# A change to a kernel

A Trainium2 kernel in Tile for eight cores. Each change is traced through the code before it is run; then its result is given, and at the end why.

## The inputs

From the reference program:

~~~python
D_MODEL = 1024
BATCH = 1
SEQ = 512
DEPTH = 1
CHUNK = 64
Q_BLOCK = 128
FOX_HEADS = 8
FOX_HEAD_DIM = 64
FOX_WIDTH = FOX_HEADS * FOX_HEAD_DIM
MLSTM_HEADS = 4
MLSTM_INNER = D_MODEL
MLSTM_V_DIM = MLSTM_INNER // MLSTM_HEADS
MLSTM_QK_DIM = MLSTM_V_DIM // 2
CONV_WIDTH = 4
D_FF = -(-(8 * D_MODEL) // (3 * 256)) * 256
FOX_FORGET_BIAS = 3.0
MLSTM_FORGET_BIAS = 3.0
LN_EPS = 1e-5
IN_SPLITS = (FOX_WIDTH, FOX_WIDTH, FOX_WIDTH, FOX_HEADS,
             MLSTM_INNER, MLSTM_INNER, MLSTM_HEADS, MLSTM_HEADS, MLSTM_INNER,
             D_MODEL, D_MODEL)
D_IN = sum(IN_SPLITS)
kernel_name = "hybrid_fox_mlstm_adaln_deepnorm_block"
_first_inputs = setup_float32
_narrow_inputs = setup_float32
~~~

## The kernel

This version passes the check below. Parts that the changes do not touch are left out, as marked.

~~~python
from concourse import mybir
import concourse.bass as bass
from concourse.libnrt import PhysicalAddress, get_dma_mask_from_physical, logical_to_physical_core_id
from concourse.kernels.custom_comms.operand import DstId, remote_transfer
BF = mybir.dt.bfloat16
F32 = mybir.dt.float32
AF = mybir.ActivationFunctionType
OP = mybir.AluOpType
AX = mybir.AxisListType
ET = mybir.EngineType
G = [list(range(8))]
ALPHA = 2.0 ** 0.25
EPS = 1e-5
C_FQ, C_FK, C_FV, C_FF = 0, 512, 1024, 1536
C_MU, C_MV, C_MI, C_MF, C_MO = 1544, 2568, 3592, 3596, 3600
C_GA, C_GB = 4624, 5648
def input_shard_spec():
    a = ("core_a", "core_b", "hbm")
    h = ("core_a", "core_b")
    return {
# ... lines 21 to 28 stand in the diff
        "w_pa": (None, None, a),
        "w_ffn_down": (None, a, None),
    }
def kernel(tc, ins, outs):
    nc = tc.nc
    SP, ACT, DVE, PE, PL = nc.sync, nc.scalar, nc.vector, nc.tensor, nc.gpsimd
    ds = bass.ds
    with tc.sbuf_pool(name="sb", bufs=1) as p, tc.psum_pool(name="ps", bufs=1) as pp:
        def T(name, shape, dt=BF, tag=None):
            return p.tile(shape, dt, name=name, tag=tag or name)
        def B(name, dt=F32):
            return pp.tile([128, 512], dt, name=name, tag="b", bufs=8)
        def after(inst, on):
# ... lines 42 to 54 stand in the diff
        oall = T("oall", [128, 2, 8, 256])
# ... lines 56 to 64 stand in the diff
                i = names.index(nm)
# ... lines 66 to 94 stand in the diff
            PL.memset(ident[:], 0.0)
            PL.affine_select(out=ident[:], in_=ident[:], compare_op=OP.not_equal, fill=1.0, base=0,
                             pattern=[[-1, 128]], channel_multiplier=1)
            identf = T("identf", [128, 128], F32)
            PL.memset(identf[:], 0.0)
            PL.affine_select(out=identf[:], in_=identf[:], compare_op=OP.not_equal, fill=1.0, base=0,
# ... lines 101 to 103 left out
            PL.memset(wn[:, :, 192:194], 0.0)
            warm = T("warm", [1, 1], F32)
            DVE.memset(warm[:], 0.0)
            nhalf = T("nhalf", [128, 4], F32)
            DVE.memset(nhalf[:], -0.5)
            onesf = T("onesf", [128, 128], F32)
            DVE.memset(onesf[:], 1.0)
            zeros = T("zeros", [128, 512])
# ... lines 112 to 119 stand in the diff
            DVE.memset(self_[:], 0.0)
            rows = T("rows", [40, 128])
            DVE.memset(rows[:], 0.0)
# ... lines 123 to 145 stand in the diff
                for i, src in enumerate(srcs):
                    DVE.bn_stats(st[:, 6 * i:6 * i + 6], src)
                DVE.tensor_copy(st[0:64, w:2 * w], st[64:128, 0:w])
                DVE.tensor_copy(st[64:128, w:2 * w], st[0:64, 0:w])
                mv = T("mv" + nm, [128, 2], F32)
# ... lines 151 to 159 stand in the diff
            ACT.activation(sc_th[:], cT[:], AF.Tanh, scale=0.5)
            cs1 = T("cs1", [128, 1], F32)
# ... lines 162 to 169 stand in the diff
                for j in range(n):
                    PE.matmul(ps[:, j:j + 1], lhsT=wada[:, 128 * (lo + j):128 * (lo + j + 1)], rhs=cs[:],
                              start=True, stop=True)
                part = T(f"modp{lo}", [128, n], F32)
                ACT.copy(part[:], ps[:, 0:n])
                return part
            def mod_sum(lo, n, allp):
                mod = T(f"mod{lo}", [128, n], F32)
                DVE.tensor_reduce(mod[:], allp[:].rearrange("p r f -> p f r"), axis=AX.X, op=OP.add)
                DVE.tensor_tensor(out=mod[:], in0=mod[:], in1=badaT[:, lo:lo + n], op=OP.add)
                return mod
            def norm_gather(src, mv, rs, nm, names2, mid=None):
# ... lines 182 to 187 left out
                for i, (lo, hi) in enumerate(((0, 128), (128, 512))):
                    ps = B("psT" + nm, BF)
                    for j in range(lo, hi, 128):
                        PE.transpose(ps[:, j - lo:j - lo + 128], n_[:, j:j + 128], ident[:])
                    last = (ACT.copy if i else DVE.tensor_copy)(nT[:, lo:hi], ps[:, 0:hi - lo])
                    if i == 0 and mid:
                        mid()
                    waits.append(exch(names2[i], nT[:, lo:hi], **AG))
                return waits, last
            psb = B("psbada")
            PE.matmul(psb[:, 0:48], lhsT=bada[:], rhs=ident[0:48, 0:48], start=True, stop=True)
            ACT.copy(badaT[:], psb[:, 0:48])
# ... lines 200 to 205 stand in the diff
            w_h[1]()
            tri = T("tri", [128, 128])
            PL.memset(tri[:], 1.0)
            PL.affine_select(out=tri[:], in_=tri[:], compare_op=OP.is_ge, fill=0.0, base=0,
                             pattern=[[1, 128]], channel_multiplier=-1)
            maskneg = T("maskneg", [128, 128])
            PL.memset(maskneg[:], 0.0)
            PL.affine_select(out=maskneg[:], in_=maskneg[:], compare_op=OP.is_ge, fill=-1e30, base=0,
                             pattern=[[-1, 128]], channel_multiplier=1)
            qaug = T("qaug", [128, 512])
            PL.memset(qaug[64:128, :], 1.0)
            wqk = oall[:, 0, :, 0:128]
# ... lines 218 to 332 stand in the diff
                      start=True, stop=False, skip_group_check=True)
            for q in range(2):
                for s_ in (1, 2, 3):
                    PE.matmul(nF[:, :, s_:4], lhsT=ones[:, 0:128], rhs=nh[:, q, :, 0:4 - s_], start=False,
# ... lines 337 to 349 stand in the diff
            DVE.tensor_copy(nFs[:], psC[:, 4:8])
            psr = B("psrow")
# ... lines 352 to 408 stand in the diff
                ps = psS[i] = B("psS")
                w = 128 * (i + 1)
                PE.matmul(ps[:, w - 128:w], lhsT=ident[:], rhs=maskneg[:], start=True, stop=False, skip_group_check=True)
                PE.matmul(ps[:, 0:w], lhsT=qaug[:, 128 * i:w], rhs=kaug[:, 0:w], start=False, stop=True,
                          skip_group_check=True)
            nm = T("nm", [128, 4], F32)
            sm = T("sm", [128, 4], F32)
            rc = T("rc", [128, 4], F32)
            def fox_max(i):
                DVE.tensor_reduce(nm[:, i:i + 1], psS[i][:, 0:128 * (i + 1)], axis=AX.X, op=OP.max, negate=True)
# ... lines 419 to 425 left out
            def nat_mm(t):
                psns[t] = B(f"psnat{t}")
                PE.matmul(psns[t][:, 0:NW], lhsT=ones[:, 0:128], rhs=brn[:, 0:NW], start=True, stop=False)
                for k in range(8):
                    PE.matmul(psns[t][:, 0:NW], lhsT=hT[:, k, 128 * t:128 * t + 128], rhs=wn[:, k, :],
                              start=False, stop=k == 7)
            W = [T(f"W{j}", [128, 512 - 128 * j]) for j in range(4)]
            psST = [None] * 4
            def st_mm(j):
                w = 512 - 128 * j
                ps = B("psST")
                PE.matmul(ps[:, 0:w], lhsT=mkT[:, 128 * j:128 * j + 128], rhs=mqT[:, 128 * j:512], start=True, stop=True)
# ... lines 438 to 448 stand in the diff
            fox_exp(3)
            nat_mm(1)
            fox_S(2)
            ACT.copy(nat[:, 1, :], psns[1][:, 0:194])
            fox_max(2)
            fox_exp(2)
            nat_mm(2)
            fox_S(1)
            ACT.copy(nat[:, 2, :], psns[2][:, 0:194])
# ... lines 458 to 461 left out
            ACT.copy(nat[:, 3, :], psns[3][:, 0:194])
            fox_max(0)
            DVE.tensor_reduce(ecol[:], mdg[:], axis=AX.X, op=OP.add)
            DVE.tensor_tensor(out=ecol[:], in0=nFs[:], in1=ecol[:], op=OP.subtract)
# ... lines 466 to 469 left out
            psN, psD = B("psN"), B("psD")
            for i in range(4):
                for j in range(i + 1):
# ... lines 473 to 485 stand in the diff
                w = 512 - 128 * j
                for i in range(j, 4):
                    PE.transpose(ps[:, 128 * (i - j):128 * (i - j) + 128], P[i][:, 128 * j:128 * j + 128], ident[:])
                (ACT.copy if j % 2 == 0 else DVE.tensor_copy)(PT[j][:], ps[:, 0:w])
            rden = T("rden", [128, 4], F32)
            rd2 = T("rd2", [128, 4], F32)
            DVE.scalar_tensor_tensor(out=rden[:], in0=psD[:, 0:4], scalar=-1.0, in1=ecol[:], op0=OP.mult, op1=OP.max)
            DVE.tensor_tensor(out=rden[:], in0=psD[:, 0:4], in1=rden[:], op=OP.max)
            for i in (1, 0):
# ... lines 495 to 500 stand in the diff
                for k in range(8):
                    PE.matmul(psmo[:, 128 * t:128 * t + 128], lhsT=hT[:, k, 128 * t:128 * t + 128], rhs=wmo[:, k, :],
                              start=False, stop=k == 7)
            mth = T("mth", [128, 512])
            ACT.activation(mth[:], psmo[:], AF.Tanh, scale=0.5)
            w_hs()
            hb = T("hb", [128, 2], F32)
            DVE.tensor_scalar(out=hb[:], in0=bcol[:, 2:4], scalar1=0.5, scalar2=None, op0=OP.mult)
            ghalf = T("ghalf", [128, 128])
            DVE.tensor_scalar(out=ghalf[:], in0=mhg[:], scalar1=0.5, scalar2=None, op0=OP.mult)
            gth = [T("gth0", [128, 512]), T("gth1", [128, 512])]
            def gate_mm(gi, wg):
                ps = B("psg")
                for k in range(8):
                    PE.matmul(ps[:], lhsT=wg[:, k, :], rhs=hT[:, k, :], start=k == 0, stop=k == 7)
                ACT.activation(gth[gi][:], ps[:], AF.Tanh, scale=0.5, bias=hb[:, gi:gi + 1])
            gs = T("gs", [128, 4, 128])
            def gs_op(t):
                DVE.scalar_tensor_tensor(out=gs[:, t, :], in0=mth[:, 128 * t:128 * t + 128], scalar=1.0, in1=ghalf[:],
# ... lines 520 to 525 stand in the diff
                    PE.matmul(psO[0:64, 128 * i:128 * i + 128], lhsT=nat[:, j, 128:192],
# ... lines 527 to 569 stand in the diff
            for b_ in range(4):
                PE.matmul(psya[:], lhsT=wpa[:, b_, :], rhs=atta[:, b_, :], start=b_ == 0, stop=b_ == 3)
# ... lines 572 to 577 stand in the diff
            wo = T("wo", [128, 8, 1024])
            wov = ins["w_out"][0].rearrange("(k p) f -> p k f", p=128)
            def halves(name, src):
                t_ = T(name, [128, 512])
                for hh in range(2):
                    SP.dma_start(out=t_[64 * hh:64 * hh + 64, :],
                                 in_=src[0:1, 512 * hh:512 * hh + 512].broadcast_to([64, 512]))
                return t_
            for q in range(4):
                d_ = SP.dma_start(out=wo[:, 2 * q:2 * q + 2, :], in_=wov[:, 2 * q:2 * q + 2, :])
                if q == 0:
                    after(d_, n_ready)
                if q == 2:
                    after(d_, hm_ready)
            l1g = halves("l1g", ins["ln1_g"])
            l1b = halves("l1b", ins["ln1_b"])
            SP.dma_start(out=wada[:, 3072:6144], in_=ins["w_ada"][0][:, 3072:6144])
            wf = T("wf", [128, 8, 704])
            wfv = ins["w_ffn_in"][0].rearrange("(k p) f -> p k f", p=128)
            SP.dma_start(out=wf[:, :, 0:352], in_=wfv[:, :, ds(pid * 352, 352)])
            SP.dma_start(out=wf[:, :, 352:704], in_=wfv[:, :, ds(pid * 352 + 2816, 352)])
            wd = T("wd", [128, 3, 1024], tag="D")
# ... lines 600 to 618 stand in the diff
                    for k in range(4):
                        PE.matmul(ps[:, 128 * k:128 * k + 128],
                                  lhsT=gcol[:, 4 * q + k:4 * q + k + 1].to_broadcast([128, 128]), rhs=ident[:],
                                  start=True, stop=True)
                    ACT.copy(out[:, 512 * q:512 * q + 512], ps[:])
            for hf in range(2):
                for r in range(4):
                    for k in range(8):
                        rr = 4 * hf + r
                        PE.matmul(psy[hf][:, 64 * r:64 * r + 64], lhsT=wpb[:, k, 128 * rr:128 * rr + 128],
                                  rhs=hma[:, k, :], start=k == 0, stop=k == 7)
# ... lines 630 to 677 left out
            warmup(13)
            pso = [B("pso0"), B("pso1")]
            for q in range(2):
                for a_ in range(2):
                    PE.matmul(pso[q][:, 0:256], lhsT=al[:, a_, :], rhs=x1[:, 256 * q:256 * q + 256], start=a_ == 0,
# ... lines 683 to 688 stand in the diff
            l2g = halves("l2g", ins["ln2_g"])
            l2b = halves("l2b", ins["ln2_b"])
            DVE.tensor_scalar(out=badaT[:, 32:40], in0=badaT[:, 32:40], scalar1=1.0, scalar2=None, op0=OP.add)
            mod3 = mod_sum(24, 24, moda3)
            g2h = T("g2h", [128, 8])
            DVE.tensor_copy(g2h[:], mod3[:, 16:24])
            g2bc = T("g2bc", [128, 1024])
            bcast_row(g2h, g2bc)
# ... lines 697 to 703 stand in the diff
                i_ = h2A[0][:, :, 0, h, :] if j == 0 else h2A[1][:, :, j - 1, h, :]
                DVE.tensor_scalar(out=hT2[:, k, :].rearrange("p (t r q) -> p r t q", t=4, r=8),
                                  in0=i_.rearrange("p r (t q) -> p r t q", t=4),
                                  scalar1=mod3[:, 8 + k:9 + k], scalar2=mod3[:, k:k + 1], op0=OP.mult, op1=OP.add)
# ... lines 708 to 711 left out
            for k in range(3):
                m = MS[k][1]
                DVE.tensor_tensor(out=wd[0:m, k, :], in0=wd[0:m, k, :], in1=g2bc[0:m, :], op=OP.mult)
# ... lines 715 to 733 left out
            def down_mm(ps, c, tp, ks):
                for k in ks:
                    for t in (2 * tp, 2 * tp + 1):
                        m = MS[k][1]
                        PE.matmul(ps[:, 256 * (t % 2):256 * (t % 2) + 256], lhsT=hid[0:m, k, 128 * t:128 * t + 128],
                                  rhs=wd[0:m, k, 256 * c:256 * c + 256], start=k == 0 and t % 2 == 0, stop=k == 2,
                                  skip_group_check=True)
            CS = ((0, 0), (1, 0), (0, 1), (1, 1))
            for c, (hf, q) in enumerate(CS):
# ... lines 743 to 747 left out
                for tp in range(2):
                    down_mm(pss[tp], cw, tp, (2,) if c == 0 else (0, 1, 2))
                    (ACT.copy if tp else DVE.tensor_copy)(part[:, c, 2 * tp:2 * tp + 2, :].rearrange("p t f -> p (t f)"),
                                                          pss[tp][:])
                r_waits.append(exch(f"r{c}", part[:, c], rearrange="R (S q) t f -> S (R q) t f", sizes={"S": 8}))
            for w_ in r_waits:
                w_()
            for c, (hf, q) in enumerate(CS):
                for t in range(4):
                    PE.matmul(pso[q][64 * hf:64 * hf + 64, 0:256], lhsT=rsel[:, 64 * t:64 * t + 64], rhs=recv[:, c, t, :],
# ... lines 758 to 775 stand in the diff
                (SP if hf else ACT).dma_start(out=ov[:, :, 512 * hf + 256 * i:512 * hf + 256 * i + 256],
                                              in_=oall[64 * hf:64 * hf + 64, i])
~~~

## The check

Each version is built for the chip and then run in the instruction-level simulator with its race detector on. The run must end, and the outputs must be finite and agree with the reference within bounds. A version can fail by a data race, a semaphore race, a deadlock, NaN or inf, wrong values, a read of memory that it has not written, or a refusal by the build. The simulator fills memory that was never written with NaN and refuses most reads of bytes that still belong to an earlier tile. Tile gives a tile its slot at its first write; tiles of one tag take their slots in the order in which the code first writes them, while other ready work may be reordered; a deadlock over slots is found when the kernel is built. The race detector takes semaphore waits and drains, with what follows from them, as order. Queue order serves between TensorE's matmuls and transposes, except in the row-tile case below; on another engine it does not order a compute instruction's write after an earlier compute instruction's read, whatever the distance. It also counts as data races, when nothing orders them, two engines on one PSUM bank and 32-partition quadrant, reads included; two matmuls from different row tiles of one tiling mode into one bank and quadrant; and two Pool instructions in which different Q7 cores both read or both write the same 16 partitions, the cores being counted from each operand's start partition. A wait on an engine's compute instruction covers its earlier compute instructions. Most reads of SBUF or PSUM bytes last written under another tensor's name are refused, padding included.

## Change 1, to the kernel above

~~~diff
--- before.py
+++ after.py
@@ -21,8 +21,8 @@
         "x": (None, a, None),
         "c": (None, a),
         "w_ada": (None, a, None),
-        "conv_w": (None, None, h),
-        "conv_b": (None, h),
+        "conv_w": (None, None, a),
+        "conv_b": (None, a),
         "w_mq": (None, h, None, None),
         "w_mk": (None, h, None, None),
         "mh_norm_g": (None, a),
@@ -42,13 +42,14 @@
             tc.add_manual_dep(inst.ins, on.ins.name,
                               mybir.DependencyInfo(mybir.DependencyClass.Sync, mybir.DependencyReason.DATA),
                               reason="load behind an exchange")
+        ux = T("ux", [128, 512])
         moda1 = T("moda1", [128, 8, 16], F32)
         moda2 = T("moda2", [128, 8, 8], F32)
         moda3 = T("moda3", [128, 8, 24], F32)
         hA = [T(f"hA{i}", [128, 8, n, 2, 64]) for i, n in ((0, 1), (1, 3))]
         gA = [T(f"gA{i}", [128, 8, 64]) for i in range(2)]
         atta = T("atta", [128, 4, 512])
-        hsa = T("hsa", [128, 8, 8], F32)
+        hsa = T("hsa", [128, 2, 24], F32)
         hma = T("hma", [128, 8, 64])
         h2A = [T(f"h2A{i}", [128, 8, n, 2, 64]) for i, n in ((0, 1), (1, 3))]
         recv = T("recv", [128, 4, 4, 256])
@@ -56,9 +57,9 @@
         def fl(t):
             return t[:].rearrange("p r j h t -> p r (j h t)")
         rdst = [recv[:, c] for c in range(4)]
-        names = ["moda1", "h0", "h1", "ga", "gb", "att", "hs", "hm", "moda2", "moda3", "h20", "h21", "r0", "r1", "r2", "r3", "o0", "o1"]
-        dests = [moda1[:], fl(hA[0]), fl(hA[1]), gA[0][:], gA[1][:], atta[:], hsa[:], hma[:], moda2[:], moda3[:],
-                 fl(h2A[0]), fl(h2A[1])] + rdst + [oall[:, 0], oall[:, 1]]
+        names = ["moda1", "h0", "h1", "ga", "gb", "att", "hs", "hm", "moda2", "moda3", "h20", "h21", "r0", "r1", "r2", "r3", "o0", "o1", "u"]
+        dests = [moda1[:], fl(hA[0]), fl(hA[1]), gA[0][:], gA[1][:], atta[:], hsa[:, 1], hma[:], moda2[:], moda3[:],
+                 fl(h2A[0]), fl(h2A[1])] + rdst + [oall[:, 0], oall[:, 1], ux[:]]
         with tc.collective(replica_groups=G, shared_outs=dests, sems=len(dests)) as cc, \
                 tc.manual_schedule(engines={ET.PE, ET.Activation, ET.DVE, ET.SP, ET.Pool}):
             def exch(nm, src, **kw):
@@ -66,29 +67,41 @@
                 d = dests[i]
                 inc = cc.remote_dma_broadcast_einops(d, src, remote_sem=cc.sems[i], **kw)
                 return lambda: cc.wait_inc(cc.sems[i], inc, acquire=[d])
+            def pair_send(nm, src):
+                i = names.index(nm)
+                for arm in tc.SwitchCoreId([ET.Pool]):
+                    phys = logical_to_physical_core_id(arm.logical ^ 1, arm.node_id_4, trn_type="TRN2")
+                    mask = get_dma_mask_from_physical(arm.pa.phys, phys)
+                    assert mask == 0xFFFF
+                    cc.remote_dma_fused([remote_transfer(
+                        dst_ids=[DstId(rid=arm.pa.rid, pnc=PhysicalAddress.from_phys(phys).pnc)],
+                        dma_engine_mask=mask, remote_sem=cc.sems[i].sem, src=src, dst=dests[i])])
+                return lambda: cc.wait_inc(cc.sems[i], 16, acquire=[dests[i]])
             AG = dict(repeat="R p f -> S p R f")
             TOK = dict(rearrange="R p (S t) -> S p R t", sizes={"S": 8})
             xo = T("xo", [128, 512])
             SP.dma_start(out=xo[0:64, :], in_=ins["x"][0][:, 0:512])
             ACT.dma_start(out=xo[64:128, :], in_=ins["x"][0][:, 512:1024])
             cT = T("cT", [128, 1])
-            SP.dma_start(out=cT[:], in_=ins["c"][0].rearrange("(p o) -> p o", o=1))
+            ACT.dma_start(out=cT[:], in_=ins["c"][0].rearrange("(p o) -> p o", o=1))
+            pid = SP.partition_id()
+            hd = pid // 2
             wada = T("wada", [128, 6144])
             SP.dma_start(out=wada[:, 0:2048], in_=ins["w_ada"][0][:, 0:2048])
+            win = ins["w_in"][0].rearrange("(k p) f -> p k f", p=128)
+            wmu = T("wmu", [128, 8, 128], tag="D")
+            SP.dma_start(out=wmu[:], in_=win[:, :, ds(pid * 128 + C_MU, 128)])
             bada = T("bada", [48, 128])
             SP.dma_start(out=bada[:], in_=ins["b_ada"][0].rearrange("(j p) -> j p", p=128))
             brow = T("brow", [1, 6672], tag="C")
             SP.dma_start(out=brow[:], in_=ins["b_in"][:, :])
-            win = ins["w_in"][0].rearrange("(k p) f -> p k f", p=128)
             wg16 = T("wg16", [128, 8, 16])
             SP.dma_start(out=wg16[:, :, 0:8], in_=win[:, :, C_FF:C_FF + 8])
             SP.dma_start(out=wg16[:, :, 8:16], in_=win[:, :, C_MI:C_MI + 8])
-            pid = SP.partition_id()
-            hd = pid // 2
-            wmu = T("wmu", [128, 8, 256], tag="D")
-            SP.dma_start(out=wmu[:], in_=win[:, :, ds(hd * 256 + C_MU, 256)])
-            cwr = T("cwr", [8, 128])
-            cbr = T("cbr", [1, 256])
+            cwr = T("cwr", [4, 128])
+            SP.dma_start(out=cwr[:], in_=ins["conv_w"][0])
+            cbr = T("cbr", [1, 128])
+            SP.dma_start(out=cbr[:], in_=ins["conv_b"][:, :])
             ones = T("ones", [128, 512])
             DVE.memset(ones[:], 1.0)
             ident = T("ident", [128, 128])
@@ -112,8 +125,8 @@
             DVE.memset(zeros[:], 0.0)
             epsc = T("epsc", [128, 1], F32)
             DVE.memset(epsc[:], EPS)
-            mu = T("mu", [128, 2, 516])
-            DVE.memset(mu[:, :, 0:3], 0.0)
+            mu = T("mu", [128, 516])
+            DVE.memset(mu[:, 0:3], 0.0)
             gpad = T("gpad", [128, 8], F32)
             DVE.memset(gpad[:], 0.0)
             self_ = T("self", [40, 4, 128])
@@ -123,23 +136,25 @@
             brn = T("brn", [128, 338])
             DVE.memset(brn[:], 0.0)
             DVE.memset(brn[0:1, 192:193], 1.0)
-            hcb = T("hcb", [128, 256])
+            hcb = T("hcb", [128, 128])
             DVE.memset(hcb[:], 0.0)
             vpid = DVE.partition_id()
             vhd = vpid // 2
-            def warmup(n, w=512):
-                ps = B("pswarm")
+            psw = B("pswarm")
+            def warmup(n, ps=None):
+                ps = ps or B("pswarm")
                 for _ in range(n):
-                    PE.matmul(ps[:, 0:w], lhsT=ones[:, 0:128], rhs=ones[:, 0:w], start=True, stop=True)
-            warmup(9)
-            DVE.tensor_copy(self_[:, :, 64], ident[0:40, 0:4])
-            DVE.tensor_copy(self_[:, :, 96], ident[0:40, 32:36])
+                    PE.matmul(ps[:], lhsT=ones[:, 0:128], rhs=ones[:], start=True, stop=True)
+            warmup(9, psw)
             rsel = T("rsel", [128, 320])
             rq = T("rq", [128, 16], F32)
             sela = T("sela", [40, 4, 128])
             selc = T("selc", [40, 4])
-            DVE.tensor_tensor(out=selc[:], in0=ident[0:40, 4:8], in1=ident[0:40, 36:40], op=OP.add)
-            DVE.tensor_copy(sela[:], selc[:].unsqueeze(2).to_broadcast([40, 4, 128]))
+            def sel_ops():
+                DVE.tensor_copy(self_[:, :, 64], ident[0:40, 0:4])
+                DVE.tensor_copy(self_[:, :, 96], ident[0:40, 32:36])
+                DVE.tensor_tensor(out=selc[:], in0=ident[0:40, 4:8], in1=ident[0:40, 36:40], op=OP.add)
+                DVE.tensor_copy(sela[:], selc[:].unsqueeze(2).to_broadcast([40, 4, 128]))
             def ln_stats(srcs, nm):
                 w = 6 * len(srcs)
                 st = T("st" + nm, [128, 2 * w], F32)
@@ -151,10 +166,8 @@
                 DVE.bn_aggr(mv[:], st[:])
                 return mv
             mvx = ln_stats([xo[:]], "x")
-            vex = T("vex", [128, 1], F32)
-            DVE.tensor_scalar(out=vex[:], in0=mvx[:, 1:2], scalar1=EPS, scalar2=None, op0=OP.add)
             rsx = T("rsx", [128, 1], F32)
-            PL.tensor_tensor(out=rsx[:], in0=vex[:], in1=nhalf[:, 0:1], op=OP.pow)
+            PL.tensor_scalar(out=rsx[:], in0=mvx[:, 1:2], scalar1=EPS, scalar2=-0.5, op0=OP.add, op1=OP.pow)
             ACT.activation(warm[:], warm[:], AF.Tanh)
             sc_th = T("sc_th", [128, 1], F32)
             ACT.activation(sc_th[:], cT[:], AF.Tanh, scale=0.5)
@@ -162,8 +175,6 @@
             ACT.activation(cs1[:], sc_th[:], AF.Copy, scale=0.5, bias=0.5)
             cs = T("cs", [128, 1])
             ACT.activation(cs[:], cT[:], AF.Copy, scale=cs1[:])
-            ACT.dma_start(out=cwr[:], in_=ins["conv_w"][0].rearrange("j (m p) -> (j m) p", p=128))
-            ACT.dma_start(out=cbr[:], in_=ins["conv_b"][:, :])
             badaT = T("badaT", [128, 48], F32)
             def mod_mm(lo, n):
                 ps = B("psm")
@@ -200,6 +211,8 @@
             part1 = mod_mm(0, 16)
             w_mod1 = exch("moda1", part1[:], **AG)
             w_h, h_ready = norm_gather(xo, mvx, rsx, "h", ("h0", "h1"))
+            sel_ops()
+            warmup(3, psw)
             ACT.activation(warm[:], warm[:], AF.Softplus)
             w_mod1()
             w_h[0]()
@@ -218,115 +231,90 @@
             after(SP.dma_start(out=wqk[:, :, 0:64], in_=win[:, :, ds(pid * 64 + C_FQ, 64)]), h_ready)
             SP.dma_start(out=wqk[:, :, 64:128], in_=win[:, :, ds(pid * 64 + C_FK, 64)])
             wmq = T("wmq", [128, 2, 128])
-            SP.dma_start(out=wmq[:], in_=ins["w_mq"][0, 0].rearrange("(k p) f -> p k f", p=128))
             wmk = T("wmk", [128, 2, 128])
-            SP.dma_start(out=wmk[:], in_=ins["w_mk"][0, 0].rearrange("(k p) f -> p k f", p=128))
+            own = pid * 128 - hd * 256
+            for w_, nm in ((wmk, "w_mk"), (wmq, "w_mq")):
+                SP.dma_start(out=w_[:, 0, :], in_=ins[nm][0, 0][ds(own, 128), :])
+                SP.dma_start(out=w_[:, 1, :], in_=ins[nm][0, 0][ds(own * -1 + 128, 128), :])
             SP.dma_start(out=wn[:, :, 0:128], in_=win[:, :, ds(pid * 128 + C_MV, 128)])
             SP.dma_start(out=wn[:, :, 128:192], in_=win[:, :, ds(pid * 64 + C_FV, 64)])
             wmo = oall[:, 0, :, 128:256]
             SP.dma_start(out=wmo[:], in_=win[:, :, ds(pid * 128 + C_MO, 128)])
-            SP.dma_start(out=wada[:, 2048:3072], in_=ins["w_ada"][0][:, 2048:3072])
-            wga = oall[:, 1, :, 0:128]
-            SP.dma_start(out=wga[:], in_=win[:, :, ds(pid * 128 + C_GA, 128)])
-            wgb = oall[:, 1, :, 128:256]
-            SP.dma_start(out=wgb[:], in_=win[:, :, ds(pid * 128 + C_GB, 128)])
-            mhg = T("mhg", [128, 128])
-            SP.dma_start(out=mhg[:], in_=ins["mh_norm_g"][0:1, :].broadcast_to([128, 128]))
-            wpa = T("wpa", [128, 4, 128])
-            for r in range(8):
-                SP.dma_start(out=wpa[16 * r:16 * r + 16, :, :],
-                             in_=ins["w_pa"][0][64 * r:64 * r + 64, :].rearrange("(b a) f -> a b f", a=16))
-            wpb = T("wpb", [128, 8, 1024])
-            wpv = ins["w_pb"][0].rearrange("(k p) f -> p k f", p=128)
-            d_wpb = [SP.dma_start(out=wpb[:, 2 * q:2 * q + 2, :], in_=wpv[:, 2 * q:2 * q + 2, :]) for q in range(4)]
             def rsel_ops():
                 DVE.memset(rsel[:], 0.0)
                 DVE.tensor_reduce(rq[:], ident[:].rearrange("p (r q) -> p q r", q=16), axis=AX.X, op=OP.add)
                 DVE.tensor_copy(rsel[:].rearrange("p (t z) -> p t z", z=80)[:, :, 0:16],
                                 rq[:].unsqueeze(1).to_broadcast([128, 4, 16]))
             ppid = PE.partition_id()
-            phd = ppid // 2
             psc = B("psbias")
             def bcolmm(col, off, n=128):
                 PE.matmul(psc[0:n, col:col + 1], lhsT=brow[0:1, ds(off, n)], rhs=ones[0:1, 0:1], start=True, stop=True)
-            warmup(4)
-            bcolmm(0, phd * 256 + C_MU)
-            bcolmm(1, phd * 256 + (C_MU + 128))
+            bcolmm(0, ppid * 128 + C_MU)
             bcolmm(2, ppid * 128 + C_GA)
             bcolmm(3, ppid * 128 + C_GB)
             bcolmm(12, ppid * 64 + C_FQ, 64)
             bcolmm(13, ppid * 64 + C_FK, 64)
-            PE.matmul(psc[:, 4:12], lhsT=cwr[:], rhs=ident[0:8, 0:8], start=True, stop=True)
-            warmup(2)
+            PE.matmul(psc[:, 4:8], lhsT=cwr[:], rhs=ident[0:4, 0:4], start=True, stop=True)
+            warmup(4, psw)
             DVE.tensor_scalar(out=badaT[:, 8:16], in0=badaT[:, 8:16], scalar1=1.0, scalar2=None, op0=OP.add)
             DVE.tensor_copy(brn[0:1, 194:202], brow[:, C_FF:C_FF + 8])
             DVE.tensor_copy(brn[0:1, 202:210], brow[:, C_MI:C_MI + 8])
-            DVE.tensor_copy(brn[0:1, 0:128], brow[:, ds(vpid * 128 + C_MV, 128)])
-            DVE.tensor_copy(brn[0:1, 128:192], brow[:, ds(vpid * 64 + C_FV, 64)])
-            DVE.tensor_copy(brn[0:1, 210:338], brow[:, ds(vpid * 128 + C_MO, 128)])
             DVE.tensor_scalar(out=hcb[0:1, :], in0=cbr[:], scalar1=0.5, scalar2=None, op0=OP.mult)
             mod1 = mod_sum(0, 16, moda1)
-            bcol = T("bcol", [128, 12], F32)
+            bcol = T("bcol", [128, 8], F32)
             bq = T("bq", [128, 1], F32)
             bk = T("bk", [128, 1], F32)
-            def bias_ops():
-                DVE.tensor_copy(bcol[:], psc[:, 0:12])
-                DVE.tensor_scalar(out=bq[0:64, :], in0=psc[0:64, 12:13], scalar1=0.125, scalar2=None, op0=OP.mult)
-                DVE.tensor_copy(bk[64:128, :], psc[0:64, 13:14])
             hT = T("hT", [128, 8, 512], tag="hT")
+            KO = (0, 4, 1, 2, 5, 3, 7, 6)
             def modulate(k):
                 o_ = hT[:, k, :].rearrange("p (r t) -> p r t", r=8)
                 j, h = k % 4, k // 4
                 i_ = hA[0][:, :, 0, h, :] if j == 0 else hA[1][:, :, j - 1, h, :]
-                if k in (4, 6):
+                if k in (4, 5, 6):
                     ACT.activation(o_, i_, AF.Identity, scale=mod1[:, 8 + k:9 + k], bias=mod1[:, k:k + 1])
                 else:
                     DVE.tensor_scalar(out=o_, in0=i_, scalar1=mod1[:, 8 + k:9 + k], scalar2=mod1[:, k:k + 1],
                                       op0=OP.mult, op1=OP.add)
-            for k in (0, 4):
+            cdiag = T("cdiag", [128, 4, 128])
+            modulate(0)
+            modulate(4)
+            DVE.tensor_copy(bcol[:], psc[:, 0:8])
+            DVE.tensor_scalar(out=bq[0:64, :], in0=psc[0:64, 12:13], scalar1=0.125, scalar2=None, op0=OP.mult)
+            DVE.tensor_copy(bk[64:128, :], psc[0:64, 13:14])
+            for j in range(4):
+                DVE.tensor_scalar(out=cdiag[:, j, :], in0=ident[:], scalar1=bcol[:, 4 + j:5 + j], scalar2=0.5,
+                                  op0=OP.mult, op1=OP.mult)
+            for k in KO[2:]:
                 modulate(k)
-            bias_ops()
-            cdiag = T("cdiag", [128, 8, 128])
-            def cdiag_op(j, m):
-                DVE.tensor_scalar(out=cdiag[:, 2 * j + m, :], in0=ident[:], scalar1=bcol[:, 4 + 2 * j + m:5 + 2 * j + m],
-                                  scalar2=0.5, op0=OP.mult, op1=OP.mult)
-            cdiag_op(0, 0)
-            cdiag_op(1, 0)
-            cdiag_op(2, 0)
-            cdiag_op(3, 0)
-            for k in (1, 5, 2, 6, 3, 7):
-                modulate(k)
-            psmu = [B("psmu0"), B("psmu1")]
-            def mu_mm(m, kh):
-                for k in ((0, 4) if kh == 0 else (1, 5, 2, 6, 3, 7)):
-                    PE.matmul(psmu[m][:], lhsT=wmu[:, k, 128 * m:128 * m + 128], rhs=hT[:, k, :],
-                              start=k == 0, stop=k == 7)
-            mu_mm(0, 0)
-            mu_mm(1, 0)
-            mu_mm(0, 1)
-            psg = B("psg16")
+            psmu, psg = B("psmu"), B("psg16")
             for t in range(4):
-                PE.matmul(psg[:, 16 * t:16 * t + 16], lhsT=ones[:, 0:128], rhs=brn[:, 194:210], start=True, stop=False)
-                for k in range(8):
+                PE.matmul(psg[:, 16 * t:16 * t + 16], lhsT=ones[:, 0:128], rhs=brn[:, 194:210], start=t == 0, stop=False,
+                          skip_group_check=True)
+            for i, k in enumerate(KO):
+                PE.matmul(psmu[:], lhsT=wmu[:, k, :], rhs=hT[:, k, :], start=i == 0, stop=i == 7)
+                for t in range(4):
                     PE.matmul(psg[:, 16 * t:16 * t + 16], lhsT=hT[:, k, 128 * t:128 * t + 128], rhs=wg16[:, k, :],
-                              start=False, stop=k == 7)
-            mu_mm(1, 1)
+                              start=False, stop=i == 7, skip_group_check=True)
             g16 = T("g16", [128, 4, 16], F32)
             DVE.tensor_copy(g16[:].rearrange("p t g -> p (t g)"), psg[:, 0:64])
             gsel = T("gsel", [128, 2, 4], F32)
             DVE.tensor_copy(gsel[:, 0, :].unsqueeze(2), g16[:, :, ds(vpid, 1)])
             DVE.tensor_copy(gsel[:, 1, :].unsqueeze(2), g16[:, :, ds(vhd + 12, 1)])
             nls = T("nls", [128, 2, 4], F32)
+            ACT.activation(mu[:, 3:515], psmu[:], AF.Identity, bias=bcol[:, 0:1])
             ACT.activation(nls[:], gsel[:], AF.Softplus, scale=-1.0)
             ACT.activation(warm[:], warm[:], AF.Exp)
             DVE.tensor_copy(gpad[:, 4:8].unsqueeze(2), g16[:, :, ds(vhd + 8, 1)])
-            DVE.tensor_scalar(out=mu[:, 0, 3:515], in0=psmu[0][:], scalar1=bcol[:, 0:1], scalar2=None, op0=OP.add)
             nh = T("nh", [128, 2, 2, 4])
             DVE.tensor_copy(nh[:, 0], nls[:])
             DVE.tensor_tensor(out=nh[:, 1], in0=nls[:], in1=nh[:, 0], op=OP.subtract)
-            ACT.activation(mu[:, 1, 3:515], psmu[1][:], AF.Identity, bias=bcol[:, 1:2])
-            for j in range(4):
-                cdiag_op(j, 1)
+            uo = T("uo", [128, 512])
+            pscv = B("pscv")
+            PE.matmul(pscv[:], lhsT=hcb[:], rhs=ones[:], start=True, stop=False)
+            def conv_mm(j):
+                PE.matmul(pscv[:], lhsT=cdiag[:, j, :], rhs=mu[:, j:j + 512], start=False, stop=j == 3)
+            conv_mm(0)
+            conv_mm(1)
             psC = B("psC")
             nF = psC[:, 0:8].rearrange("p (g t) -> p g t", g=2)
             PE.matmul(psC[:, 0:8], lhsT=tri[:], rhs=nh[:, 0].rearrange("p g t -> p (g t)"),
@@ -337,13 +325,8 @@
                               stop=False, skip_group_check=True)
             PE.matmul(psC[:, 0:8], lhsT=tri[:], rhs=nh[:, 1].rearrange("p g t -> p (g t)"),
                       start=False, stop=True, skip_group_check=True)
-            u = T("u", [128, 2, 512])
-            pscv = [B("pscv0"), B("pscv1")]
-            def conv_mm(m):
-                PE.matmul(pscv[m][:], lhsT=hcb[:, 128 * m:128 * m + 128], rhs=ones[:], start=True, stop=False)
-                for j in range(4):
-                    PE.matmul(pscv[m][:], lhsT=cdiag[:, 2 * j + m, :], rhs=mu[:, m, j:j + 512], start=False, stop=j == 3)
-            conv_mm(0)
+            conv_mm(2)
+            conv_mm(3)
             aF = T("aF", [128, 8], F32)
             DVE.tensor_tensor(out=aF[:], in0=psC[:, 0:8], in1=gpad[:], op=OP.add)
             nFs = T("nFs", [128, 4], F32)
@@ -352,57 +335,74 @@
             PE.transpose(psr[0:8, 0:128], aF[:], identf[:])
             DVE.tensor_copy(rows[0:8, :], psr[0:8, 0:128])
             DVE.tensor_tensor(out=rows[32:40, :], in0=psr[0:8, 0:128], in1=rows[0:8, :], op=OP.subtract)
-            conv_mm(1)
+            th = T("cth0", [128, 512])
+            ACT.activation(th[:], pscv[:], AF.Tanh)
+            u_ready = DVE.scalar_tensor_tensor(out=uo[:], in0=th[:], scalar=1.0, in1=pscv[:], op0=OP.add, op1=OP.mult)
+            w_u = pair_send("u", uo[:])
+            psqk = B("psqk")
+            def qk_mm(k):
+                PE.matmul(psqk[:], lhsT=wqk[:, k, :], rhs=hT[:, k, :], start=k == 0, stop=k == 7)
+            for k in range(2):
+                qk_mm(k)
             psA = B("psA")
             for i in range(4):
                 PE.matmul(psA[:, 128 * i:128 * i + 128], lhsT=sela[:, i, :], rhs=rows[:], start=True, stop=True)
             psF = B("psF")
             for i in range(4):
                 PE.matmul(psF[:, 128 * i:128 * i + 128], lhsT=self_[:, i, :], rhs=rows[:], start=True, stop=True)
-            th = [T("cth0", [128, 512]), T("cth1", [128, 512])]
+            for k in range(2, 8):
+                qk_mm(k)
             Mb = T("Mb", [128, 512], F32, tag="taff")
             kaug = T("kaug", [128, 512])
-            ACT.activation(th[0][:], pscv[0][:], AF.Tanh)
-            DVE.scalar_tensor_tensor(out=u[:, 0, :], in0=th[0][:], scalar=1.0, in1=pscv[0][:], op0=OP.add, op1=OP.mult)
-            ACT.activation(th[1][:], pscv[1][:], AF.Tanh)
-            DVE.scalar_tensor_tensor(out=u[:, 1, :], in0=th[1][:], scalar=1.0, in1=pscv[1][:], op0=OP.add, op1=OP.mult)
+            ACT.copy(kaug[64:128, :], psF[64:128, :])
             DVE.tensor_tensor_scan(Mb[:], psA[:], zeros[:], 0.0, OP.max, OP.max)
-            ACT.copy(kaug[64:128, :], psF[64:128, :])
-            mqT = T("mqT", [128, 512])
-            mkT = T("mkT", [128, 512])
-            psmq, psmk = B("psmq"), B("psmk")
-            psqk = B("psqk")
-            part2 = mod_mm(16, 8)
-            w_m2 = exch("moda2", part2[:], **AG)
-            def mqk_mm(m):
-                PE.matmul(psmk[:], lhsT=wmk[:, m, :], rhs=u[:, m, :], start=m == 0, stop=m == 1)
-                PE.matmul(psmq[:], lhsT=wmq[:, m, :], rhs=u[:, m, :], start=m == 0, stop=m == 1)
-            w_m2()
-            def qk_mm(k):
-                PE.matmul(psqk[:], lhsT=wqk[:, k, :], rhs=hT[:, k, :], start=k == 0, stop=k == 7)
-            for k in range(4):
-                qk_mm(k)
-            mqk_mm(0)
-            mqk_mm(1)
-            for k in range(4, 8):
-                qk_mm(k)
+            after(SP.dma_start(out=wada[:, 2048:3072], in_=ins["w_ada"][0][:, 2048:3072]), u_ready)
+            wga = oall[:, 1, :, 0:128]
+            SP.dma_start(out=wga[:], in_=win[:, :, ds(pid * 128 + C_GA, 128)])
+            wgb = oall[:, 1, :, 128:256]
+            SP.dma_start(out=wgb[:], in_=win[:, :, ds(pid * 128 + C_GB, 128)])
+            mhg = T("mhg", [128, 128])
+            SP.dma_start(out=mhg[:], in_=ins["mh_norm_g"][0:1, :].broadcast_to([128, 128]))
+            wpa = T("wpa", [128, 4, 128])
+            SP.dma_start(out=wpa[:], in_=ins["w_pa"][0].rearrange("(p b) f -> p b f", b=4))
+            wpb = T("wpb", [128, 8, 1024])
+            wpv = ins["w_pb"][0].rearrange("(k p) f -> p k f", p=128)
+            def wpb_load(q):
+                return SP.dma_start(out=wpb[:, 2 * q:2 * q + 2, :], in_=wpv[:, 2 * q:2 * q + 2, :])
+            wpb_load(0)
+            wpb_load(1)
             ecol = T("ecol", [128, 4], F32)
             E = [T(f"E{j}", [128, 512 - 128 * j]) for j in range(4)]
             def e_op(j):
                 ACT.activation(E[j][:], Mb[:, 128 * j:512], AF.Exp, scale=-1.0, bias=aF[:, 4 + j:5 + j])
                 PL.affine_select(out=E[j][:, 0:128], in_=E[j][:, 0:128], compare_op=OP.is_ge, fill=0.0, base=0,
                                  pattern=[[1, 128]], channel_multiplier=-1)
-            ACT.activation(mqT[:], psmq[:], AF.Copy, scale=128.0 ** -0.5)
-            DVE.tensor_copy(mkT[:], psmk[:])
+            mqT = T("mqT", [128, 512])
+            mkT = T("mkT", [128, 512])
+            psmk, psmq = B("psmk"), B("psmq")
+            def mqk_mm(m, u_):
+                PE.matmul(psmk[:], lhsT=wmk[:, m, :], rhs=u_[:], start=m == 0, stop=m == 1)
+                PE.matmul(psmq[:], lhsT=wmq[:, m, :], rhs=u_[:], start=m == 0, stop=m == 1)
+            mqk_mm(0, uo)
+            w_u()
             e_op(0)
             ACT.activation(qaug[0:64, :], psqk[0:64, :], AF.Identity, scale=0.125, bias=bq[0:64, :])
+            DVE.tensor_copy(brn[0:1, 0:128], brow[:, ds(vpid * 128 + C_MV, 128)])
+            DVE.tensor_copy(brn[0:1, 128:192], brow[:, ds(vpid * 64 + C_FV, 64)])
+            DVE.tensor_copy(brn[0:1, 210:338], brow[:, ds(vpid * 128 + C_MO, 128)])
             DVE.tensor_scalar(out=kaug[0:64, :], in0=psqk[64:128, :], scalar1=bk[64:128, :], scalar2=None, op0=OP.add)
+            mqk_mm(1, ux)
+            DVE.tensor_copy(mkT[:], psmk[:])
+            ACT.activation(mqT[:], psmq[:], AF.Copy, scale=128.0 ** -0.5)
             e_op(1)
             e_op(2)
             e_op(3)
             mdg = T("mdg", [128, 4, 128], F32)
             PL.tensor_tensor(out=mdg[:], in0=Mb[:].rearrange("p (i t) -> p i t", i=4),
                              in1=identf[:].unsqueeze(1).to_broadcast([128, 4, 128]), op=OP.mult)
+            part2 = mod_mm(16, 8)
+            w_m2 = exch("moda2", part2[:], **AG)
+            w_m2()
             P = [T(f"P{i}", [128, 128 * (i + 1)]) for i in range(4)]
             psS = [None] * 4
             def fox_S(i):
@@ -438,11 +438,11 @@
                 psST[j] = ps
             def w_op(j):
                 DVE.tensor_tensor(out=W[j][:], in0=psST[j][:, 0:512 - 128 * j], in1=E[j][:], op=OP.mult)
+            nat_mm(0)
             for j in range(4):
                 st_mm(j)
             for j in range(4):
                 w_op(j)
-            nat_mm(0)
             fox_S(3)
             ACT.copy(nat[:, 0, :], psns[0][:, 0:194])
             fox_max(3)
@@ -473,13 +473,11 @@
                     wj = W[j][:, 128 * (i - j):128 * (i - j) + 128]
                     PE.matmul(psN[:, 128 * i:128 * i + 128], lhsT=wj, rhs=nat[:, j, 0:128], start=j == 0, stop=j == i)
                     PE.matmul(psD[:, i:i + 1], lhsT=wj, rhs=nat[:, j, 192:193], start=j == 0, stop=j == i)
-            hst = T("hst", [128, 4, 6], F32)
-            hmv = T("hmv", [128, 4, 2], F32)
             for i in range(4):
-                DVE.bn_stats(hst[:, i, :], psN[:, 128 * i:128 * i + 128])
-            for i in range(4):
-                n_ready = DVE.bn_aggr(hmv[:, i, :], hst[:, i, :])
-            w_hs = exch("hs", hmv[:].rearrange("p a b -> p (a b)"), **AG)
+                n_ready = DVE.bn_stats(hsa[:, 0, 6 * i:6 * i + 6], psN[:, 128 * i:128 * i + 128])
+            w_hs = pair_send("hs", hsa[:, 0])
+            after(wpb_load(2), n_ready)
+            wpb_load(3)
             PT = [T(f"PT{j}", [128, 512 - 128 * j]) for j in range(4)]
             def pt_op(j):
                 ps = B("psPT", BF)
@@ -495,6 +493,9 @@
                 fox_norm(i)
             DVE.reciprocal(rden[:], rden[:])
             DVE.tensor_tensor(out=rd2[:], in0=rden[:], in1=rden[:], op=OP.mult)
+            mod2 = mod_sum(16, 8, moda2)
+            g1h = T("g1h", [128, 8])
+            DVE.tensor_scalar(out=g1h[:], in0=mod2[:], scalar1=0.5, scalar2=None, op0=OP.mult)
             psmo = B("psmo")
             for t in range(4):
                 PE.matmul(psmo[:, 128 * t:128 * t + 128], lhsT=ones[:, 0:128], rhs=brn[:, 210:338], start=True, stop=False)
@@ -520,6 +521,23 @@
                                          op0=OP.add, op1=OP.mult)
             for j in (3, 2, 1, 0):
                 pt_op(j)
+            g1bc = T("g1bc", [128, 512], F32)
+            xa = T("xa", [128, 512], F32)
+            psgb = B("psgb")
+            for hf in range(2):
+                for k in range(4):
+                    PE.matmul(psgb[64 * hf:64 * hf + 64, 128 * k:128 * k + 128],
+                              lhsT=g1h[:, 4 * hf + k:4 * hf + k + 1].to_broadcast([128, 64]), rhs=ident[:],
+                              start=True, stop=True)
+            ACT.copy(g1bc[:], psgb[:])
+            gate_mm(0, wga)
+            hmv = T("hmv", [128, 4, 2], F32)
+            for i in range(4):
+                DVE.bn_aggr(hmv[:, i, :], hsa[:, :, 6 * i:6 * i + 6])
+            hvar = T("hvar", [128, 4], F32)
+            DVE.tensor_tensor(out=hvar[:], in0=hmv[:, :, 1], in1=rd2[:], op=OP.mult)
+            hrs = T("hrs", [128, 4], F32)
+            PL.tensor_scalar(out=hrs[:], in0=hvar[:], scalar1=EPS, scalar2=-0.5, op0=OP.add, op1=OP.pow)
             psO = B("psO")
             for i in range(4):
                 for j in range(i + 1):
@@ -527,43 +545,25 @@
                               rhs=PT[j][:, 128 * (i - j):128 * (i - j) + 128], start=j == 0, stop=j == i)
             attT = T("attT", [64, 512])
             att_ready = ACT.copy(attT[:], psO[0:64, :])
-            w_att = exch("att", attT[:], repeat="R (b a) f -> S (R a) b f", sizes={"a": 16})
-            hp = hsa[:, ds(vhd * 2, 2), :].rearrange("p r (a b) -> p r a b", b=2)
-            h4 = T("h4", [128, 2, 4, 2], F32)
-            DVE.tensor_copy(h4[:], hp)
-            hs2 = T("hs2", [128, 4, 2], F32)
-            DVE.tensor_tensor(out=hs2[:], in0=h4[:, 0], in1=h4[:, 1], op=OP.add)
-            hdf = T("hdf", [128, 4], F32)
-            DVE.tensor_tensor(out=hdf[:], in0=h4[:, 0, :, 0], in1=h4[:, 1, :, 0], op=OP.subtract)
-            hmean = T("hmean", [128, 4], F32)
-            DVE.tensor_scalar(out=hmean[:], in0=hs2[:, :, 0], scalar1=0.5, scalar2=None, op0=OP.mult)
-            DVE.scalar_tensor_tensor(out=hdf[:], in0=hdf[:], scalar=0.25, in1=hdf[:], op0=OP.mult, op1=OP.mult)
-            hvar = T("hvar", [128, 4], F32)
-            DVE.scalar_tensor_tensor(out=hvar[:], in0=hs2[:, :, 1], scalar=0.5, in1=hdf[:], op0=OP.mult, op1=OP.add)
-            DVE.tensor_tensor(out=hvar[:], in0=hvar[:], in1=rd2[:], op=OP.mult)
-            hve = T("hve", [128, 4], F32)
-            DVE.tensor_scalar(out=hve[:], in0=hvar[:], scalar1=EPS, scalar2=None, op0=OP.add)
-            hrs = T("hrs", [128, 4], F32)
-            PL.tensor_tensor(out=hrs[:], in0=hve[:], in1=nhalf[:], op=OP.pow)
+            w_att = exch("att", attT[:], repeat="R (a b) f -> S (R a) b f", sizes={"a": 16})
             hn = T("hn", [128, 4, 128])
             hmT = T("hmT", [128, 512])
             for t in range(4):
                 gs_op(t)
             for t in range(4):
-                DVE.scalar_tensor_tensor(out=hn[:, t, :], in0=psN[:, 128 * t:128 * t + 128], scalar=hmean[:, t:t + 1],
+                DVE.scalar_tensor_tensor(out=hn[:, t, :], in0=psN[:, 128 * t:128 * t + 128], scalar=hmv[:, t, 0:1],
                                          in1=gs[:, t, :], op0=OP.subtract, op1=OP.mult)
-            gate_mm(1, wgb)
             hfac = T("hfac", [128, 4], F32)
             DVE.tensor_tensor(out=hfac[:], in0=hrs[:], in1=rden[:], op=OP.mult)
-            psh = B("psh", BF)
+            psh = [B("psh0", BF), B("psh1", BF)]
             for t in range(4):
                 DVE.tensor_scalar(out=hn[:, t, :], in0=hn[:, t, :], scalar1=hfac[:, t:t + 1], scalar2=None, op0=OP.mult)
-                PE.transpose(psh[:, 128 * t:128 * t + 128], hn[:, t, :], ident[:])
-            DVE.tensor_copy(hmT[:, 0:256], psh[:, 0:256])
-            hm_ready = ACT.copy(hmT[:, 256:512], psh[:, 256:512])
+                PE.transpose(psh[t // 2][:, 128 * (t % 2):128 * (t % 2) + 128], hn[:, t, :], ident[:])
+            ACT.copy(hmT[:, 0:256], psh[0][:, 0:256])
+            hm_ready = DVE.tensor_copy(hmT[:, 256:512], psh[1][:, 0:256])
             w_hm = exch("hm", hmT[:], **TOK)
             w_att()
-            gate_mm(0, wga)
+            gate_mm(1, wgb)
             w_gb = exch("gb", gth[1][:], **TOK)
             ACT.activation(warm[:], epsc[0:1, :], AF.Sqrt)
             psya = B("psya")
@@ -572,6 +572,7 @@
             yaf = T("yaf", [128, 512])
             DVE.scalar_tensor_tensor(out=yaf[:], in0=gth[0][:], scalar=1.0, in1=psya[:], op0=OP.add, op1=OP.mult)
             w_ga = exch("ga", yaf[:], **TOK)
+            DVE.tensor_scalar(out=xa[:], in0=xo[:], scalar1=ALPHA, scalar2=None, op0=OP.mult)
             w_hm()
             w_gb()
             w_ga()
@@ -600,19 +601,6 @@
             psy = [B("psyb0"), B("psyb1")]
             yb = T("yb", [128, 512])
             y = T("y", [128, 8, 64])
-            mod2 = mod_sum(16, 8, moda2)
-            g1h = T("g1h", [128, 8])
-            DVE.tensor_scalar(out=g1h[:], in0=mod2[:], scalar1=0.5, scalar2=None, op0=OP.mult)
-            g1bc = T("g1bc", [128, 512], F32)
-            psgb = B("psgb")
-            for hf in range(2):
-                for k in range(4):
-                    PE.matmul(psgb[64 * hf:64 * hf + 64, 128 * k:128 * k + 128],
-                              lhsT=g1h[:, 4 * hf + k:4 * hf + k + 1].to_broadcast([128, 64]), rhs=ident[:],
-                              start=True, stop=True)
-            ACT.copy(g1bc[:], psgb[:])
-            xa = T("xa", [128, 512], F32)
-            DVE.tensor_scalar(out=xa[:], in0=xo[:], scalar1=ALPHA, scalar2=None, op0=OP.mult)
             def bcast_row(gcol, out):
                 for q in range(2):
                     ps = B("psgb")
@@ -683,6 +671,7 @@
                               stop=False, skip_group_check=True)
             warmup(4)
             w_h2, h2_ready = norm_gather(x1, mv1, rs1, "h2", ("h20", "h21"))
+            warmup(4)
             after(SP.dma_start(out=wd[:, 0:2, :],
                                in_=ins["w_ffn_down"][0][0:256, :].rearrange("(k p) f -> p k f", p=128)), h2_ready)
             SP.dma_start(out=wd[0:96, 2, :], in_=ins["w_ffn_down"][0][256:352, :])
@@ -697,7 +686,6 @@
             ACT.activation(warm[:], warm[:], AF.Silu)
             w_h2[0]()
             w_h2[1]()
-            warmup(3)
             hT2 = T("hT2", [128, 8, 512], tag="hT")
             def modulate2(k):
                 j, h = k % 4, k // 4
@@ -758,18 +746,19 @@
                               start=False, stop=t == 3, skip_group_check=True)
             ob = T("ob", [128, 2, 256])
             ln_affine([pso[0][:, 0:256], pso[1][:, 0:256]], l2g, l2b, "z2", [ob[:, 0], ob[:, 1]])
-            for i in range(2):
-                osem = cc.sems[names.index(f"o{i}")]
-                for arm in tc.SwitchCoreId([ET.Pool]):
-                    base = arm.logical - arm.logical % 8
-                    phys = [logical_to_physical_core_id(base + r, arm.node_id_4, trn_type="TRN2") for r in range(8)]
+            osem = [cc.sems[names.index(f"o{i}")] for i in range(2)]
+            for arm in tc.SwitchCoreId([ET.Pool]):
+                base = arm.logical - arm.logical % 8
+                phys = [logical_to_physical_core_id(base + r, arm.node_id_4, trn_type="TRN2") for r in range(8)]
+                for i in range(2):
                     cc.remote_dma_fused([remote_transfer(
                         dst_ids=[DstId(rid=arm.pa.rid, pnc=PhysicalAddress.from_phys(phys[0]).pnc)],
                         dma_engine_mask=get_dma_mask_from_physical(arm.pa.phys, phys[0]),
-                        remote_sem=osem.sem, src=ob[:, i], dst=oall[:, i, arm.logical % 8, :])])
-                    if arm.logical % 8 == 0:
-                        inc = sum(bin(get_dma_mask_from_physical(ph, phys[0])).count("1") for ph in phys)
-                        cc.wait_inc(osem, inc, acquire=[oall[:, i]])
+                        remote_sem=osem[i].sem, src=ob[:, i], dst=oall[:, i, arm.logical % 8, :])])
+                if arm.logical % 8 == 0:
+                    inc = sum(bin(get_dma_mask_from_physical(ph, phys[0])).count("1") for ph in phys)
+                    for i in range(2):
+                        cc.wait_inc(osem[i], inc, acquire=[oall[:, i]])
         ov = outs[0][0].rearrange("(r t) f -> t r f", r=8)
         for i in range(2):
             for hf in range(2):
~~~

### Trace

1. The diff, hunk by hunk.
 - Shard spec: `conv_w`, `conv_b` go from `h` to `a` (256 to 128 channels per core).
 - New shared tile `ux` [128,512]; `hsa` becomes [128,2,24] fp32, only `hsa[:, 1]` remote; name "u" is appended to `names` and `dests`.
 - New `pair_send`; loads reordered; `wmu` [128,8,128] (tag D), `cwr` [4,128], `cbr` [1,128].
 - `mu` [128,516], `hcb` [128,128]; `psw` is a persistent warmup bank; `sel_ops` is deferred; `rsx` comes from one Pool `tensor_scalar`.
 - `wmq`/`wmk` load own half first; the `wga`, `mhg`, `wpa`, `wpb` loads move later.
 - Bias columns: `bcolmm(1, ...)` removed, conv columns now 4:8, `bcol` [128,8].
 - One `psmu`, one `pscv`, interleaved `psg`; `uo` sent to the partner; mq/mk from `uo` and `ux`.
 - moda2 exchange after `mdg`; `nat_mm(0)` before `st_mm`.
 - Head statistics as raw `bn_stats`, paired; `g1bc`, `xa` earlier; `psh` split in two; `wpa` layout changed.
 - `warmup` placement in the tail; the output sends are merged into one switch.

2. Is the half-channel sharding consistent? `own = pid * 128 - hd * 256` gives 0 for pid 0, 128 for pid 1, 0 for pid 6 and 128 for pid 7. `ds(own * -1 + 128, 128)` gives 128, 0, 128, 0. So `w_[:, 0, :]` multiplies `uo` and `w_[:, 1, :]` multiplies the partner's `ux`. `wmu` columns start at `pid * 128 + C_MU`, the same channels. This closes.

3. Do the new semaphores line up? `names` has 19 entries, with "u" at index 18; `dests` is 12 + 4 `rdst` + 2 `oall` + `ux` = 19. "hs" stays at index 6 with `hsa[:, 1]`. `pair_send` waits for 16, and its mask is asserted to be 0xFFFF, 16 engines. Each core's Pool sends "u" before it waits in `w_u()`, and sends "hs" before `w_hs()`, so partners do not wait on each other in a cycle. `ux` is read by `mqk_mm(1, ux)` after `w_u()`, which acquires it. What the mask helper returns for a pair is not printed.

4. Does the interleaved `psg` group lose sums? The four bias matmuls use `start=t == 0`: only t=0 clears the bank's bits. t=1..3 land at columns 16, 32, 48 with clear bits and overwrite, as the Trainium skill's PSUM page states for disjoint columns. After that k=0 (i=0), k=2 (i=3) and k=6 (i=7) only add. `brn[0:1, 194:210]` is written before. Closed by the `start=t == 0` line.

5. Which columns of `psc` are written? The `bcolmm` calls write `psc[:, 0:1]`, `psc[:, 2:3]` and `psc[:, 3:4]`, each over 128 partitions, then `psc[0:64, 12:13]` and `psc[0:64, 13:14]`. The matmul `PE.matmul(psc[:, 4:8], lhsT=cwr[:], rhs=ident[0:4, 0:4], ...)` writes 4, 5, 6, 7. The set is {0, 2, 3, 4, 5, 6, 7, 12, 13}. Column 1 was written by `bcolmm(1, phd * 256 + (C_MU + 128))`, and that line is removed.

6. Who reads column 1? `DVE.tensor_copy(bcol[:], psc[:, 0:8])` reads columns 0 to 7 on all 128 partitions. Could a start flag have filled column 1? The PSUM page says that `first_mm` clears bits over the bank, not data, and that only the output's columns are set. Each matmul here has a one-column or four-column output that excludes column 1. Could another line write it? `psc` is named only in `bcolmm`, the `psc[:, 4:8]` matmul and the three DVE copies. So 128 fp32 words of column 1 are read without a write under the name `psc`. In the old code columns 0..3 and 4..11 made 0:12 complete, so the old copy was whole.

7. What do those bytes hold? If the bank is fresh, they are NaN fill; if an earlier "b" tile such as `psm` or `psT` used it, they were last written under another tensor's name, which is refused. The consumers use `bcol[:, 0:1]`, `bcol[:, 2:4]` and `bcol[:, 4 + j:5 + j]`, so `bcol[:, 1]` never reaches a result. The value is therefore harmless, yet the read itself is what the check objects to. This happens on every schedule.

8. Convolution: `mu[:, 0:3]` is zero, 3:515 comes from ACT, and j=3 reads 3:515; column 515 is never read. `cdiag[:, j, :]` uses `bcol[:, 4 + j]` times 0.5, and `hcb` row 0 holds half the bias, so `(th + 1) * pscv` is the SiLU. Correct.

9. PSUM slots: at the mq/mk stage `psqk`, `psA`, `psF`, `psmk`, `psmq` are at most five live. At `fox_S(3)`, `psnat0`, four `psST` and `psS` are six. Later `psN`, `psgb`, `psg`, `psO`, `psh0`, `psh1` are six even if none is freed. `psw` ends at `warmup(4, psw)`. No cycle over eight banks is seen.

10. Head statistics: `hsa[:, 0, 6 * i:6 * i + 6]` is written locally for i=0..3 (0:24), and the partner's block is `hsa[:, 1]`. `bn_aggr` reads `hsa[:, :, 6 * i:6 * i + 6]`, [128,2,6], after `w_hs()`. Both blocks are 128 wide, so the merged mean and variance cover 256 values. The remote write and the local writes are disjoint.

11. Attention layout: `"R (a b) f -> S (R a) b f"` with a=16 places row 64R + 4a + b at partition 16R + a, block b. `wpa` with `(p b)`, b=4, has row 4p + b = 64R + 4a + b. These agree.

12. Remaining moves: `brn[0:1, 0:192]` and 210:338 are written before `nat_mm(0)` and `psmo`. `mod2` follows `w_m2()`. `PL.tensor_scalar` reads SBUF tiles `mvx` and `hvar` only, so Pool does not touch PSUM. In the output switch core 0 sends twice and then waits on each semaphore; every other core sends both. `psh[1]` columns 0:256 are written by t=2, 3 before the DVE copy.

13. Weighing: the pair exchange, the accumulation group and the layouts close. One fault is certain and early: the copy of `psc[:, 0:8]` takes in column 1, whose writer was deleted. A refused read is the forecast; a NaN finding on the way is the lesser alternative, in case the copy itself is let through.

Verdict before the run: it reads memory that it has not written, or goes out of bounds (chance of passing: 6 in 100).

### Result

The version was refused by the build.

~~~text
AssertionError: tensor_scalar on nc.gpsimd: op0=add and op1=pow must each be one of bypass, add, subtract, mult, max, min, is_equal, is_gt, is_ge, is_le, is_lt, the Pool engine's TENSOR_SCALAR op set (neuron-cc: NCC_IXCG966 "Instruction engine check failed (Pool)"; a bit-vector op pair is a Vector-engine-only form there, NCC_IBIR766). not_equal and the bit-vector ops run on nc.vector.tensor_scalar; divide, pow, mod and abs_max on neither engine's tensor_scalar
~~~

## Trying a fix

The message refuses a `tensor_scalar` on `nc.gpsimd` with op0=add and op1=pow: pow is outside Pool's TENSOR_SCALAR set. Change 1 folded the epsilon add and the power into one such call for `rsx`; the build stops there, and the call for `hrs` repeats the slip. The message also says pow is on neither engine's `tensor_scalar`, so moving the calls to DVE would not serve. What is needed is the accepted pair: a DVE `tensor_scalar` add, then `PL.tensor_tensor` with `nhalf` as exponent. `rsx` takes `nhalf[:, 0:1]`, and `hrs` all 4 columns. Separately, step 6 of the trace holds: `psc[:, 0:8]` takes in the unwritten column 1. Copying columns 0:1 and 2:8 leaves it out, and no printed line reads `bcol[:, 1]`.

~~~diff
--- before.py
+++ after.py
@@ -168,5 +168,7 @@
             mvx = ln_stats([xo[:]], "x")
             rsx = T("rsx", [128, 1], F32)
-            PL.tensor_scalar(out=rsx[:], in0=mvx[:, 1:2], scalar1=EPS, scalar2=-0.5, op0=OP.add, op1=OP.pow)
+            vex = T("vex", [128, 1], F32)
+            DVE.tensor_scalar(out=vex[:], in0=mvx[:, 1:2], scalar1=EPS, scalar2=None, op0=OP.add)
+            PL.tensor_tensor(out=rsx[:], in0=vex[:], in1=nhalf[:, 0:1], op=OP.pow)
             ACT.activation(warm[:], warm[:], AF.Tanh)
             sc_th = T("sc_th", [128, 1], F32)
@@ -279,5 +281,6 @@
             modulate(0)
             modulate(4)
-            DVE.tensor_copy(bcol[:], psc[:, 0:8])
+            DVE.tensor_copy(bcol[:, 0:1], psc[:, 0:1])
+            DVE.tensor_copy(bcol[:, 2:8], psc[:, 2:8])
             DVE.tensor_scalar(out=bq[0:64, :], in0=psc[0:64, 12:13], scalar1=0.125, scalar2=None, op0=OP.mult)
             DVE.tensor_copy(bk[64:128, :], psc[0:64, 13:14])
@@ -538,5 +541,7 @@
             DVE.tensor_tensor(out=hvar[:], in0=hmv[:, :, 1], in1=rd2[:], op=OP.mult)
             hrs = T("hrs", [128, 4], F32)
-            PL.tensor_scalar(out=hrs[:], in0=hvar[:], scalar1=EPS, scalar2=-0.5, op0=OP.add, op1=OP.pow)
+            hve = T("hve", [128, 4], F32)
+            DVE.tensor_scalar(out=hve[:], in0=hvar[:], scalar1=EPS, scalar2=None, op0=OP.add)
+            PL.tensor_tensor(out=hrs[:], in0=hve[:], in1=nhalf[:], op=OP.pow)
             psO = B("psO")
             for i in range(4):
~~~

Both powers return to the instruction pair that the kernel above builds with, and the bias copies read only written columns. `vex` and `hve` hold 4 and 16 bytes per partition, before padding, the same tiles as before change 1. The remaining risk lies in parts that the refused build never reached: the pair exchanges, `bn_aggr` on a [128, 2, 6] view, the slots, and the merged output sends. The printed arithmetic of these closes, so a pass is likelier than not. Chance of passing: 66 in 100.

The patched version was refused by the build.

~~~text
IndexError: For AP AP { tensor: Py(0x7fe6e5090860), offset: Int(0), ap: BoxedI64Pairs([[128, 256], [1, 128]]), const_val: None, runtime_checks: RuntimeChecks(None), dep_tracking_offset: None }, index DynSlice(start=RuntimeValue(val=BinaryOp(left=RuntimeValue(val=BinaryOp(left=RuntimeValue(val=RegisterHandle(name="SP_tmp_partition_id_125", engine=SP), min_val=0, max_val=7, guaranteed_mod_val=0, out_of_modulus=1), right=RuntimeValue(val=128, min_val=128, max_val=128, guaranteed_mod_val=0, out_of_modulus=128), op=mult), min_val=0, max_val=896, guaranteed_mod_val=0, out_of_modulus=128), right=RuntimeValue(val=BinaryOp(left=RuntimeValue(val=BinaryOp(left=RuntimeValue(val=RegisterHandle(name="SP_tmp_partition_id_125", engine=SP), min_val=0, max_val=7, guaranteed_mod_val=0, out_of_modulus=1), right=RuntimeValue(val=2, min_val=2, max_val=2, guaranteed_mod_val=0, out_of_modulus=2), op=python_divide), min_val=0, max_val=3, guaranteed_mod_val=0, out_of_modulus=1), right=RuntimeValue(val=256, min_val=256, max_val=256, guaranteed_mod_val=0, out_of_modulus=256), op=mult), min_val=0, max_val=768, g
~~~

### A second try, on top of the first

The refused `tensor_scalar` calls are gone, and a fault that they hid now shows; whether the build also accepts the later patched lines is not yet seen. The message is an `IndexError` on an access pattern of 256 rows by 128, the shape of `ins["w_mk"][0, 0]`. Its start has `pid * 128`, bounded 0 to 896, on the left and `hd * 256`, bounded 0 to 768, on the right: the change's `own`. The message is cut before the result's bounds. Bounding each side alone gives -768 to 896, while 256 rows with a slice of 128 allow 0 to 128. The true values are only 0 and 128, as step 2 holds. The repair has to supply starts whose bounds are that tight: `pid % 2` and `(pid + 1) % 2`, each times 128. The second also drops the negative factor.

~~~diff
--- before.py
+++ after.py
@@ -235,8 +235,9 @@
             wmq = T("wmq", [128, 2, 128])
             wmk = T("wmk", [128, 2, 128])
-            own = pid * 128 - hd * 256
+            own = (pid % 2) * 128
+            oth = ((pid + 1) % 2) * 128
             for w_, nm in ((wmk, "w_mk"), (wmq, "w_mq")):
                 SP.dma_start(out=w_[:, 0, :], in_=ins[nm][0, 0][ds(own, 128), :])
-                SP.dma_start(out=w_[:, 1, :], in_=ins[nm][0, 0][ds(own * -1 + 128, 128), :])
+                SP.dma_start(out=w_[:, 1, :], in_=ins[nm][0, 0][ds(oth, 128), :])
             SP.dma_start(out=wn[:, :, 0:128], in_=win[:, :, ds(pid * 128 + C_MV, 128)])
             SP.dma_start(out=wn[:, :, 128:192], in_=win[:, :, ds(pid * 64 + C_FV, 64)])
~~~

For even `pid` the starts are 0 and 128, for odd `pid` 128 and 0, as before, and a remainder by 2 lies in 0 to 1, so both slices stay within 256 rows. The new risk is that the printed lines use `%` only on plain integers, never on a register value. The pair exchanges, the strided `bn_aggr` and the slots are also still unproved by a run, which keeps the chance moderate. Chance of passing: 62 in 100.

The patched version passed the check.

The pass confirms the split powers and shows that the build takes `%` on a register value and bounds it tightly enough; the patched version was not run on a chip. The patch cures both refused forms. It gives up the fused add and power for `rsx` and `hrs`, and adds no order beyond those data dependencies. No run tested the split `bcol` copy alone, so it is not proven that column 1 would have failed the check. No other printed slice needs the same mend.

## Why change 1 failed

Two rules decide the case, both enforced by the build. `pow` is not an op of `tensor_scalar` on either engine; before the change, in the printed lines, it stood only in a Pool `tensor_tensor`, which the build accepts.

The second rule came into view once the first fault was gone: a slice whose start is a register value must fit the tensor by the bounds that the build derives for the start. Those bounds come from each operand's own range, and the two uses of `pid` in `own` are not tied together. The message prints the ranges of both sides but is cut before the bounds of their difference, so this last step is inferred; the pass with remainders, which give the same starts on every core, agrees with it. Before the change `wmq` and `wmk` were loaded with static slices, and printed register starts such as `pid * 128 + C_MV` used `pid` or `hd` once.

On a chip neither fault was met, since both refusals came before a program existed.

On a chip. The build refuses this version, so no program exists and nothing reaches a chip.

The trace in hindsight. Step 12 stopped short at a true statement: "`PL.tensor_scalar` reads SBUF tiles `mvx` and `hvar` only, so Pool does not touch PSUM." It checked the memory and took the op pair as legal. The removed lines held the cue: `pow` had stood in a `tensor_tensor` with a -0.5 tile, and the change moved it to another instruction.

Step 2 computed the right values of `own` and wrote "This closes." It asked what the start is on each core, not what the build can prove about it from a subtraction of two terms in `pid`.

Step 13 ranked the `psc` column first and called that fault certain, though the build refused the version for another reason. Steps 5 and 6 recount correctly which columns are written and read, but no version that left that copy whole got past the build, so its outcome stays open.

Step 3 treats `w_u()` and `w_hs()` as Pool waits, and step 12 says that core 0 "then waits"; `cc.wait_inc` by default only declares the count, and later accesses to the acquired buffers wait for it.

To carry over. When a change fuses two instructions into one `tensor_scalar`, check each op against that instruction's own op set on its engine, apart from operand memory. When it slices by a register value, work out the bounds operand by operand as well as the true values: a difference of two terms in one register can be right on every core and still be refused, where a remainder passes.
